# A change to a kernel

A Trainium2 kernel in raw Bass. Each change is traced through the code before it is run; then its result is given, and at the end why.

## The inputs

From the reference program:

~~~python
D_MODEL = 2048
BATCH = 1
SEQ = 256
DEPTH = 2
CTX_LEN = 256
GRID_W = 64
D_MIX = D_MODEL
D_CONV = D_MIX // 2
D_RET = D_MIX - D_CONV
RET_HEADS = 8
RET_HEAD_DIM = D_RET // RET_HEADS
CONV_WIDTH = 3
CHUNK = 128
D_IN = 4 * D_CONV + 4 * D_RET
ROPE_BASE = 10000.0
RET_DECAY_OFFSET = 5.0
EPS = 1e-6
DEPTH_2 = 1
HEAD_DIM = 128
MIX_WIDTH = D_MODEL
N_HEADS_TOTAL = MIX_WIDTH // HEAD_DIM
N_HEADS_SB = N_HEADS_TOTAL // 2
N_HEADS_DIL = N_HEADS_TOTAL - N_HEADS_SB
SB_WIDTH = N_HEADS_SB * HEAD_DIM
DIL_WIDTH = N_HEADS_DIL * HEAD_DIM
IN_WIDTH = 3 * (SB_WIDTH + DIL_WIDTH)
IN_SPLITS = (SB_WIDTH, 2 * SB_WIDTH, 3 * SB_WIDTH, 3 * SB_WIDTH + DIL_WIDTH, 3 * SB_WIDTH + 2 * DIL_WIDTH)
D_FF = -(-8 * D_MODEL // (3 * 256)) * 256
PLI_DIM = 256
BLOCK = 128
DIL_GROUPS = ((128, 1), (512, 4), (2048, 16))
NUM_BUCKETS = 32
MAX_DISTANCE = 2048
RMS_EPS = 1e-6
_first_inputs = second_inputs
_narrow_inputs = second_inputs
_drawn_inputs = setup_inputs
def setup_inputs(seed=0):
    out = dict(first_inputs(seed))
    for name, value in second_inputs(seed + 1).items():
        if name != "x":
            out[name + "_2"] = value
    return out
def setup_inputs(seed=0):
    import zlib
    import numpy as np
    out = dict(_drawn_inputs(seed))
    spreads = {}
    factors = {}
    for name, (base, spread) in spreads.items():
        noise = np.random.default_rng([zlib.crc32(name.encode()), seed]).standard_normal(out[name].shape)
        drawn = base * np.exp(spread * noise) if base else spread * noise
        out[name] = jnp.asarray(drawn.astype(out[name].dtype))
    for name, factor in factors.items():
        out[name] = (out[name] * factor).astype(out[name].dtype)
    return out
~~~

## The kernel

This version passes the check below. Parts that the changes do not touch are left out, as marked.

~~~python
import numpy as np
import concourse.bass as bass
import concourse.mybir as mybir
from contextlib import ExitStack, contextmanager
P = 128
D = 2048
KT = D // P
TOK = 256
HALF = 1024
HEADS = 8
FF = 5632
FKT = FF // P
EPS = 1e-6
SLOTS = 4
LEAD = 3
SIDE_SLOTS = 2
# ... lines 17 to 24 left out
BASE, SHAPE = {}, {}
# ... lines 26 to 75 left out
    earlier = (key < q).astype(np.float32).reshape(P, 512)
    earlier = np.concatenate([earlier[:, 0:256], earlier[:, 384:512]], 1)
# ... lines 78 to 131 left out
def build(nc, a, out):
# ... lines 133 to 139 left out
    with top:
        X = sb(top, "X", [P, 4 * D])
# ... lines 142 to 157 left out
        first = ExitStack()
# ... lines 159 to 220 left out
        h_hi = sb(block2, "h_hi", [P, KT * 256], F32R)
        h_lo = sb(block2, "h_lo", [P, KT * 256], F32R)
# ... lines 223 to 225 left out
        f_hi = sb(ffn, "f_hi", [P, FKT * 256], F32R)
        f_lo = sb(ffn, "f_lo", [P, FKT * 256], F32R)
# ... lines 228 to 241 left out
        main = [top.enter_context(nc.psum_tensor(f"main{i}", [P, 512], F32)) for i in range(4)]
        aux = [top.enter_context(nc.psum_tensor(f"aux{i}", [P, 512], F32)) for i in range(4)]
        S = {}
# ... lines 245 to 250 left out
        hi_split, lo_split = sem("hi_split"), sem("lo_split")
        eaten = sem("eaten")
        a_in = [sem(f"a_in{i}") for i in range(2)]
        x_cols = [sem(f"x_cols{i}") for i in range(4)]
        free_a, free_d = sem("free_a"), sem("free_d")
        for n in ("side_col half_a half_d side_used side_sum side_T loads_c loads_p act_chain dve_chain pool_chain "
                  "consts lgx lgd cx cz csplit a_hi_split a_lo_split a_eaten sq_done sq_used x_scaled md_c md_T md_d mg_s mg_d mg_w mg_in mg1_in norm_sum norm_root norm_rstd xs_a xs_d tmp_a tmp_d "
                  "wide_in xT_ready h_hi_ready h_ready cv_y cv_q cv_done cf_s cf_q cf_r y_scaled "
# ... lines 259 to 265 stand in the diff
        amat = lambda n: maskd[:, 768 + ATTN_MATS.index(n) * P:768 + (ATTN_MATS.index(n) + 1) * P]
        wd = lambda n: wide[:, WIDE.index(n) * 512:(WIDE.index(n) + 1) * 512]
        wd3 = lambda n: wd(n).rearrange("p (b q) -> p b q", b=2)
        col = lambda n, j=0: cols[:, ds(COLS[n] + j, 1)]
        colv = lambda n, w: cols[:, COLS[n]:COLS[n] + w]
        x3 = X[:, :].rearrange("p (t d) -> p t d", t=4)
        rr = X[:, 2 * D:4 * D].rearrange("p (t d) -> p t d", t=2)
        y_of = [X[:, :].rearrange("p (k n) -> p k n", n=512),
                X[:, 2 * D:4 * D].rearrange("p (k n) -> p k n", n=256)]
        tokens = [4, 2]
        by_act = {"in0_conv", "in0_ret", "in1_conv", "in1_ret", "sb", "dil", "out2", "ffn_down", "gate"}
        done_a, done_d, na, nd = {}, {}, 1, 1
        for name, c, per, w in PHASES:
            done_a[name], done_d[name] = na, nd
# ... lines 280 to 290 left out
        def chunk_end(name, c):
            if name == "in0_conv":
                return BASE[name] + c * SHAPE[name][1]
            return BASE[name] + (c + 1) * SHAPE[name][1]
        xs4 = [qk[:].rearrange("p t n -> p (t n)"), qT[:], kT[:], dtmp[:]]
        def conv_bank(L, par, i):
            return (main[i], 0) if L == 0 else (main[2 * par + i % 2], 256 * (i // 2))
        def conv_psum(L, par, i):
            bank, c0 = conv_bank(L, par, i)
            return bank[:, c0:c0 + tokens[L] * P]
# ... lines 301 to 307 left out
        def prep_index(n):
            return {1: 2, 3: 3, 5: 4, 7: 5}[n]
        def norm_groups(k):
            return {0: (0, 1), 2: (2,), 4: (3,)}.get(k, ())
        def norm_bank(T, kg, kk):
            if T == 4:
                return aux[kk], 0
            return aux[2 * (kg % 2) + kk // 2], 256 * (kk % 2)
        out_head = [{0: ["r0"], 1: ["r1", "c"], 2: ["r2", "r3"], 3: ["r4", "r5", "g"], 4: ["r6"], 5: ["r7"], 6: ["s"], 7: []},
                    {0: ["r0"], 1: ["r1"], 2: ["r2", "r3"], 3: ["r4"], 4: ["r5", "r6"], 5: ["r7"], 6: ["s"], 7: []}]
        def run_out_head(L, k, ret, split, side, gate):
            for what in out_head[L][k]:
                if what[0] == "r":
                    ret(int(what[1]))
                elif what == "s":
                    split(7)
                elif what == "c":
# ... lines 325 to 336 left out
        def last_head(front, back, split, k):
# ... lines 338 to 359 left out
        def _(sp):
# ... lines 361 to 403 left out
            for c in range(4):
                for t in range(2):
                    sp.wait_ge(s["gt_x"], 2 * c + t + 1)
                    sp.dma_start(out[t * P:(t + 1) * P, c * 512:(c + 1) * 512], x3[:, t, c * 512:(c + 1) * 512]).then_inc(s["stored"], 16)
            sp.wait_ge(s["stored"], 128)
        @block.gpsimd
        def _(pool):
# ... lines 411 to 471 left out
            pool.wait_ge(s["fin_x"], 8)
            pool.dma_start(mixrow[:], a["rows"][1, :].partition_broadcast(P)).then_inc(s["mix_in"], 16)
            pool.wait_ge(s["eaten"], chunk_end("ffn_up", 21))
            pool.dma_start(frow[:], a["rows"][2, :].partition_broadcast(P)).then_inc(s["fr_in"], 16)
            pool.wait_ge(s["eaten"], chunk_end("ffn_down", 2) + 13)
            pool.dma_start(ptok[:], a["pT"]).then_inc(s["pt_in"], 16)
        @block.scalar
        def _(act):
# ... lines 480 to 483 left out
            def split(p, slot, w=1024):
                if isinstance(p, int) and p >= PIECES:
                    return
                act.wait_ge(raw_in[slot], 16 * ((p - slot) // SLOTS) + 16 if isinstance(p, int) else 4 * (p - slot) + 16)
                if not (isinstance(p, int) and p < SLOTS):
                    act.wait_ge(eaten, p - SLOTS + 1)
                A(w_hi[:, slot, 0:w], raw[:, slot, 0:w], ACT.Copy).then_inc(hi_split, 1)
# ... lines 491 to 515 left out
            def side_columns(chunk):
# ... lines 517 to 519 left out
                for v in range(vectors):
                    bank = aux[side_bank[chunk]] if vectors == 1 else aux[2 + v]
                    for j in range(4):
                        ins = A(side_junk, bank[:, j * P:(j + 1) * P], ACT.Copy, accum_out=side_cols[:, v, j:j + 1])
# ... lines 524 to 543 left out
            def norm_xs(m, kg):
                if kg > 0:
                    act.wait_ge(s["xT_ready"], m - 8)
# ... lines 547 to 549 left out
            def norm_step(n, L, A_cols, B_cols, kg):
                m = 8 + kg
                if kg == 0:
                    act.wait_ge(s["norm_rstd"], n + 1)
                    norm_xs(m, 0)
                    act.wait_ge(s["consts"], 5)
                act.wait_ge(s["xT_ready"], m - 7)
                act.wait_ge(s["h_ready"], m)
                for kk in range(2):
                    for b in range(2):
                        ins = A(u[:, kk, b * 256:(b + 1) * 256], aux[kk][:, b * 256:(b + 1) * 256], ACT.Identity,
                                scale=A_cols(b, 4 * kg + kk), bias=B_cols(b, 4 * kg + kk))
                ins.then_inc(s["tmp_a"], 1)
                if kg < 3:
                    norm_xs(m + 1, kg + 1)
                act.wait_ge(s["tmp_a"], m + 1)
                act.wait_ge(s["tmp_d"], m + 1)
                A(act_hi[:, kg * 2048:(kg + 1) * 2048], u[:].rearrange("p t n -> p (t n)"), ACT.Copy).then_inc(s["h_hi_ready"], 1)
            a_layer = lambda b, kt: mod_a[:, b, kt:kt + 1]
            b_layer = lambda b, kt: (modT[:, b, kt:kt + 1] if L == 0 else sideT[:, b, 16 + kt:17 + kt])
            xf = [qT, kT]
            def mix_group(kg, k):
                if k == 2:
                    act.wait_ge(s["x_grp"], kg + 1)
# ... lines 574 to 577 left out
                    ins.then_inc(s["fin_sq"], 1)
                if k == 4:
                    act.wait_ge(s["xT_ready"], 5 + kg)
                    for kk in range(4):
                        kt = 4 * kg + kk
                        bank, c0 = norm_bank(2, kg, kk)
                        ins = A(mix_hi[:, kt * 256:(kt + 1) * 256], bank[:, c0:c0 + 256], ACT.Copy, scale=mix_a[:, kt:kt + 1])
                    ins.then_inc(s["h_hi_ready"], 1)
            def prepare(n, A_cols, k, groups=None):
# ... lines 587 to 596 stand in the diff
                    act.wait_ge(s["x_grp"], 4 * j + kg + 1)
                    for t in range(2):
                        ch.link(A(xs2[:, t, :], x3[:, t, kg * 512:(kg + 1) * 512], ACT.Square, accum_out=ssq[:, t, kg:kg + 1]))
                if k == 5:
                    act.sem_inc(s["pre_sq"], 1)
                if k == 6:
                    norm_root(n, 2)
            def conv(L, e, par, k):
                W = tokens[L] * P
                if k == 0:
                    act.wait_ge(eaten, chunk_end(f"in{L}_conv", e))
                    act.wait_ge(s["cv_done"], 8 * L + e + 1)
                    A(qT[:, 0:W], conv_psum(L, par, 0), ACT.Copy).then_inc(s["half_a"], 1)
                    A(scores[:, 1024:1536][:, 0:W], conv_psum(L, par, 2), ACT.Silu).then_inc(free_a, 1)
# ... lines 611 to 613 left out
            def ret(L, e, k):
                T = tokens[L]
                if k == 0:
                    act.wait_ge(s["rt_y"], 8 * L + e + 1)
                    for t in range(0, 4, 2):
                        act.wait_ge(s["bank_done"], banks[f"in{L}_ret"] + 3 * e + t + 1)
                        lo, n = (128, 256) if t >= T else (0, 512)
                        ins = A(u[:, t, lo:lo + n], main[t][:, lo:lo + n], ACT.Copy)
                        if t == 0:
                            ins.then_inc(s["half_a"], 1)
                    ins.then_inc(free_a, 1)
                if k == 1:
                    act.wait_ge(free_d, done_d[f"in{L}_ret"] + e + 1)
                    act.wait_ge(free_a, done_a[f"in{L}_ret"] + e + 1)
# ... lines 628 to 647 left out
            def branch(j, L):
                W = tokens[L] * P
                if j < 7:
                    act.wait_ge(eaten, BASE[f"in{L}_ret"] + 57 + (j if L == 0 else j // 2))
# ... lines 652 to 658 left out
            def out_layer(L, e, k):
# ... lines 660 to 665 left out
                if k == 2:
                    act.sem_inc(s["out_sq"], 1)
            def early_heads(j):
                act.wait_ge(s["a_y"], 2 * j + 3)
                A(o_hi[:, ds(512 * j, 512)], X[:, ds(2 * D + 512 * j, 512)], ACT.Copy).then_inc(s["p_hi_ready"], 1)
            def front(name, e, par, k):
                n = e + (8 if name == "dil" else 0)
                if k == 0:
                    act.wait_ge(s["norm_rstd"], 4)
                    act.wait_ge(s["bank0_done"], n + 1)
                    A(u2s[:, par, 0, :], main[2 * par][:, 0:384], ACT.Copy, scale=scale_h[:, 0:1]).then_inc(free_a, 1)
# ... lines 677 to 686 left out
                elif k == 4:
                    act.wait_ge(s["d_L"], e + 1)
                    ch.link(A(t2[:, 0:256], t1[:, 0:256], ACT.Exp, bias=rmax[:, 0:1], accum_out=rsums[:, par, 0:1]))
                    ch.link(A(t2[:, 256:384], t1[:, 256:384], ACT.Exp, bias=rmax[:, 1:2], accum_out=rsums[:, par, 1:2]))
                    act.sem_inc(s["d_p"], 1)
            def back(name, e, par, k):
# ... lines 693 to 696 left out
                if k == 4:
                    act.wait_ge(s["a_o"], n + 1)
                    if name == "dil":
                        act.wait_ge(s["d_r"], e + 1)
                    for t in range(2):
                        sc = rsums[:, par, t:t + 1] if name == "dil" else 1.0
                        ch.link(A(hjunk[:], aux[3][:, t * P:(t + 1) * P], ACT.Square, scale=sc, accum_out=hsq[:, t:t + 1]))
                    A(hroot[:], hsq[:], ACT.Sqrt, bias=col("eps"), scale=1.0 / P).then_inc(s["a_sq"], 1)
            def plain_out(name, e, par, k):
                if k == 0:
                    act.wait_ge(free_a, done_a[name] + e)
                    act.wait_ge(eaten, chunk_end(name, e))
# ... lines 709 to 715 stand in the diff
                    act.wait_ge(s["f_g"], e + 1)
                    A(fs, fs, ACT.Silu).then_inc(s["f_s"], 1)
                if k == 2:
                    act.wait_ge(s["f_p"], e + 1)
                    pause()
                    A(f_hi[:, ds(e * 512, 512)], ff, ACT.Copy).then_inc(s["f_hi"], 1)
            def gate(e, par, k):
                if k == 0:
                    act.wait_ge(s["norm_rstd"], 8)
                    act.wait_ge(eaten, chunk_end("gate", e))
                    if e > 0:
                        act.wait_ge(s["gt_x"], 2 * e)
                    for t in range(2):
                        ins = A(sig[:, t, :], main[2 * par + t][:, :], ACT.Sigmoid, scale=scale_h[:, t:t + 1])
                    ins.then_inc(free_a, 1)
            def first_affine(kg, half):
                n = 2 * kg + half
                kt = 2 * n
                act.wait_ge(s["consts"], kg + 1)
                act.wait_ge(s["x_scaled"], kt + 1)
                if n > 1:
                    act.wait_ge(s["h_ready"], n - 1)
                for b in range(2):
                    ins = A(u[:, 2 * half, b * 256:(b + 1) * 256], X[:, kt * 512 + b * 256:kt * 512 + (b + 1) * 256], ACT.Identity,
                            scale=mod_a[:, b, kt:kt + 1], bias=modT[:, b, kt:kt + 1])
                ins.then_inc(s["tmp_a"], 1)
            def first_high(kg, half):
# ... lines 743 to 745 left out
                A(act_hi[:, n * 1024:(n + 1) * 1024], u[:, 2 * half:2 * half + 2, :].rearrange("p t n -> p (t n)"), ACT.Copy).then_inc(s["h_hi_ready"], 1)
            def mod_copy(i):
                act.wait_ge(eaten, 8 * i + 8)
# ... lines 749 to 753 left out
            act.sem_inc(free_a, 1)
# ... lines 755 to 761 left out
            for p in range(LEAD):
                split(p, p)
            for q in range(LAST - LEAD):
# ... lines 765 to 779 left out
                split(q + LEAD, (q + LEAD) % SLOTS)
# ... lines 781 to 845 left out
            def proj_out(k):
                act.wait_ge(eaten, BASE["proj"] + k + 1)
# ... lines 848 to 854 left out
            first = BASE["proj"] + LEAD
# ... lines 856 to 868 left out
        def _(dve):
            ch = Chain(dve, s["dve_chain"])
            V = nc.vector
            def split(p, slot, w=1024):
                if isinstance(p, int) and p >= PIECES:
                    return
                dve.wait_ge(hi_split, p + 1)
                V.tensor_tensor(out=w_lo[:, slot, 0:w], in0=raw[:, slot, 0:w], in1=w_hi[:, slot, 0:w].bitcast(F32), op=ALU.subtract).then_inc(lo_split, 1)
            def phase(name, head, epi, last=False):
                chunks, per, _ = SHAPE[name]
                base = BASE[name]
                def body(c, cs, step):
                    for k in range(per):
                        step(k)
                        last = name == "in0_ret" and isinstance(c, int) and c == 7
# ... lines 884 to 914 left out
            def side_piece(chunk, k):
# ... lines 916 to 921 left out
                for j in range(2):
                    for v in range(vectors):
                        to = side_acc[:, chunk % 2 if vectors == 1 else v, :]
                        w, cs = side_raw[:, k % SIDE_SLOTS, j * 512:(j + 1) * 512], cvec[:, 4 * k + 2 * j + v:4 * k + 2 * j + v + 1]
                        if k == 0 and j == 0:
                            ins = V.tensor_scalar(out=to, in0=w, scalar1=cs, scalar2=None, op0=ALU.mult)
                        else:
                            ins = V.scalar_tensor_tensor(out=to, in0=w, scalar=cs, in1=to, op0=ALU.mult, op1=ALU.add)
# ... lines 930 to 946 left out
            def layer_step(L, A_cols, B_cols, kg):
# ... lines 948 to 950 left out
                dve.wait_ge(s["xT_ready"], m - 7)
                for kk in range(2, 4):
                    for b in range(2):
                        ins = V.tensor_scalar(out=u[:, kk, b * 256:(b + 1) * 256], in0=aux[kk][:, b * 256:(b + 1) * 256],
                                              scalar1=A_cols(b, 4 * kg + kk), scalar2=B_cols(b, 4 * kg + kk), op0=ALU.mult, op1=ALU.add)
# ... lines 956 to 959 left out
                dve.wait_ge(s["h_hi_ready"], m + 1)
                cs = slice(kg * 2048, (kg + 1) * 2048)
                V.tensor_tensor(out=act_lo[:, cs], in0=u[:].rearrange("p t n -> p (t n)"), in1=act_hi[:, cs].bitcast(F32), op=ALU.subtract).then_inc(s["h_ready"], 1)
                dve.wait_ge(s["h_ready"], m + 1)
            def norm_step(n, T, tmp, hi, lo, A_cols, B_cols, kg):
                m = 4 * prep_index(n) + kg
                dve.wait_ge(s["xT_ready"], m - 7)
                dve.wait_ge(s["h_hi_ready"], m + 1)
                for kk in range(4):
                    kt = 4 * kg + kk
                    bank, c0 = norm_bank(T, kg, kk)
                    for b in range(T // 2):
                        src = bank[:, c0 + b * 256:c0 + b * 256 + 256]
                        sl = slice(kt * T * P + b * 256, kt * T * P + b * 256 + 256)
                        if B_cols:
                            ch.link(V.tensor_scalar(out=tmp[:, b * 256:b * 256 + 256], in0=src, scalar1=A_cols(b, kt), scalar2=B_cols(b, kt), op0=ALU.mult, op1=ALU.add))
                            ins = V.tensor_tensor(out=lo[:, sl], in0=tmp[:, b * 256:b * 256 + 256], in1=hi[:, sl].bitcast(F32), op=ALU.subtract)
                        else:
                            ins = V.scalar_tensor_tensor(out=lo[:, sl], in0=src, scalar=A_cols(b, kt), in1=hi[:, sl].bitcast(F32), op0=ALU.mult, op1=ALU.subtract)
                        if kk < 3 or b < T // 2 - 1:
                            ch.link(ins)
                ins.then_inc(s["h_ready"], 1)
                dve.wait_ge(s["h_ready"], m + 1)
            a_layer = lambda b, kt: mod_a[:, b, kt:kt + 1]
            b_layer = lambda b, kt: (modT[:, b, kt:kt + 1] if L == 0 else sideT[:, b, 16 + kt:17 + kt])
            xf = [qT, kT]
            def mix_group(kg, k):
                if k == 1:
                    if kg == 0:
                        dve.wait_ge(s["gate_row"], 16)
                    else:
                        dve.wait_ge(s["fin_sq"], kg)
                    cs = slice(kg * 512, (kg + 1) * 512)
                    for t in range(2):
                        ins = V.tensor_tensor(out=xf[t][:], in0=x3[:, t, cs], in1=gates[:, 1, cs], op=ALU.mult)
                    ins.then_inc(s["x_grp"], 1)
                if k == 5:
                    norm_step(3, 2, None, mix_hi, mix_lo, lambda b, kt: mix_a[:, kt:kt + 1], None, kg)
            def early_heads(j):
                dve.wait_ge(s["p_hi_ready"], 17 + j)
                V.tensor_tensor(out=o_lo[:, ds(512 * j, 512)], in0=X[:, ds(2 * D + 512 * j, 512)], in1=o_hi[:, ds(512 * j, 512)].bitcast(F32),
# ... lines 1001 to 1009 stand in the diff
                    split(first, first % SLOTS)
                    x_group(1)
                    low(0)
                    split(first + 1, (first + 1) % SLOTS)
                    x_group(2)
                    low(1)
                    split(first + 2, (first + 2) % SLOTS)
                    x_group(3)
                    split(first + 3, (first + 3) % SLOTS)
                elif k == 0:
# ... lines 1020 to 1029 left out
                if k == 6:
                    dve.wait_ge(s["pre_sq"], prep_index(n) - 3)
                    norm_sum(n, 2, scale_h)
            def conv(L, e, par, k):
# ... lines 1034 to 1037 left out
                if k == 0:
                    dve.wait_ge(eaten, chunk_end(f"in{L}_conv", e))
# ... lines 1040 to 1049 left out
                if k == 4:
# ... lines 1051 to 1053 left out
                    dve.wait_ge(free_a, done_a[f"in{L}_conv"] + e + 1)
# ... lines 1055 to 1060 left out
            def ret(L, e, k):
# ... lines 1062 to 1064 left out
                if k == 0:
                    for t in (1, 3):
                        if t == 1:
                            dve.wait_ge(s["bank_done"], banks[f"in{L}_ret"] + 3 * e + 2)
                        else:
                            dve.wait_ge(eaten, chunk_end(f"in{L}_ret", e))
                        lo, w = (128, 256) if t >= T else (0, 512)
                        ins = V.tensor_copy(out=u[:, t, lo:lo + w], in_=main[t][:, lo:lo + w])
# ... lines 1073 to 1076 left out
                    dve.wait_ge(free_a, done_a[f"in{L}_ret"] + e + 1)
                    ch.link(V.tensor_tensor(out=qk[:], in0=u[:, 0:2, 0:256], in1=wd3("cos"), op=ALU.mult))
                    halves = lambda ap: ap.rearrange("p t (a h f) -> p t a h f", a=4, h=2)
                    src, dst, sn = halves(u[:, 0:2, 0:256]), halves(rot), halves(wd3("sin"))
# ... lines 1081 to 1122 left out
            def split_step(n, hi, lo, src, W, k):
                dve.wait_ge(s["p_hi_ready"], 8 * n + k + 1)
                V.tensor_tensor(out=lo[:, 2 * k * W:2 * (k + 1) * W], in0=src(k), in1=hi[:, 2 * k * W:2 * (k + 1) * W].bitcast(F32), op=ALU.subtract).then_inc(s["p_lo_ready"], 1)
# ... lines 1126 to 1130 left out
            def out_layer(L, e, par, k):
                T = tokens[L]
                if k == 0:
                    if L == 1:
                        dve.wait_ge(eaten, chunk_end(f"out{L}", e))
                    dve.wait_ge(s["mg_in"] if L == 0 else s["mg1_in"], 32 if L == 0 else 16)
                    for t in range(T):
                        gt = gates[:, t // 2, ds(512 * e, 512)]
                        if L == 0:
                            dve.wait_ge(s["bank_done"] if t < 3 else eaten, banks["out0"] + 3 * e + t + 1 if t < 3 else chunk_end("out0", e))
                        ins = V.tensor_tensor(out=u[:, t, :], in0=main[(2 * par if L else 0) + t][:, :], in1=gt, op=ALU.mult)
# ... lines 1142 to 1150 left out
            def front(name, e, par, k):
                n = e + (8 if name == "dil" else 0)
                if k == 0:
                    dve.wait_ge(eaten, chunk_end(name, e))
                    V.tensor_scalar(out=u2s[:, par, 1, :], in0=main[2 * par + 1][:, 0:384], scalar1=scale_h[:, 1:2], scalar2=None, op0=ALU.mult).then_inc(free_d, 1)
                if name == "sb":
                    neg = maskd[:, 0:384]
                    if k == 4:
# ... lines 1159 to 1164 left out
                        ch.link(V.scalar_tensor_tensor(out=t3[:], in0=aux[1][:, 0:384], scalar=P ** -0.5, in1=t2[:], op0=ALU.mult, op1=ALU.subtract))
                else:
                    if k == 3:
# ... lines 1168 to 1173 left out
                        V.tensor_reduce(out=rmax[:, 1:2], in_=t1[:, 256:384], axis=AX.X, op=ALU.max, negate=True).then_inc(s["d_L"], 1)
                    if k == 6:
                        dve.wait_ge(s["d_pT"], e + 1)
                        V.tensor_copy(out=aT[:, 0:384], in_=aux[2][:, 0:384]).then_inc(s["a_aT"], 1)
                        dve.wait_ge(s["d_p"], e + 1)
                        V.reciprocal(out=rsums[:, par, :], in_=rsums[:, par, :]).then_inc(s["d_r"], 1)
                        dve.wait_ge(s["d_r"], e + 1)
            def back(name, e, par, k):
# ... lines 1182 to 1188 left out
                if k == 5:
                    dve.wait_ge(s["a_sq"], n + 1)
                    ch.link(V.reciprocal(out=hr[:], in_=hroot[:]))
                    if name == "dil":
                        ch.link(V.tensor_tensor(out=hr[:], in0=hr[:], in1=rsums[:, par, :], op=ALU.mult))
                    for t in range(2):
                        ins = V.tensor_scalar(out=on[:, t, :], in0=aux[3][:, t * P:(t + 1) * P], scalar1=hr[:, t:t + 1], scalar2=None, op0=ALU.mult)
                    ins.then_inc(s["a_n"], 1)
                if k == 7:
                    dve.wait_ge(s["a_yT"], n + 1)
                    V.tensor_scalar(out=y_of[1][:, ds(n, 1), :].rearrange("p a n -> p (a n)"), in0=aux[0][:, 0:256], scalar1=col("head", n), scalar2=None,
                                    op0=ALU.mult).then_inc(s["a_y"], 1)
# ... lines 1201 to 1214 stand in the diff
                blocks = lambda ap: ap.rearrange("p (b n) -> p b n", b=2)
                inv = inv_row[:].unsqueeze(1).to_broadcast([P, 2, 256])
                if k == 0:
                    dve.wait_ge(eaten, chunk_end("ffn_up", e))
                    V.tensor_tensor(out=blocks(fs), in0=blocks(main[2 * par][:, :]), in1=inv, op=ALU.mult).then_inc(s["f_g"], 1)
                    V.tensor_tensor(out=blocks(ff), in0=blocks(main[2 * par + 1][:, :]), in1=inv, op=ALU.mult).then_inc(free_d, 1)
                if k == 1:
                    dve.wait_ge(free_d, done_d["ffn_up"] + e + 1)
                    dve.wait_ge(s["f_s"], e + 1)
                    V.tensor_tensor(out=ff, in0=ff, in1=fs, op=ALU.mult).then_inc(s["f_p"], 1)
                if k == 2:
                    dve.wait_ge(s["f_hi"], e + 1)
                    sl = ds(e * 512, 512)
                    V.tensor_tensor(out=f_lo[:, sl], in0=ff, in1=f_hi[:, sl].bitcast(F32), op=ALU.subtract).then_inc(s["f_lo"], 1)
                    dve.wait_ge(s["f_lo"], e + 2)
            def up_start(k):
                prepare(5, ln("ffnpre"), residual, k)
                if k == 6:
                    for t in range(2):
                        ins = V.tensor_scalar(out=diag[t], in0=mat("ident"), scalar1=scale_h[:, t:t + 1], scalar2=None, op0=ALU.mult)
                    ins.then_inc(s["inv_d"], 1)
                if k == 7:
                    dve.wait_ge(s["inv_T"], 1)
                    V.tensor_copy(out=inv_row[:], in_=aux[0][:, 0:256]).then_inc(s["inv_in"], 1)
                    dve.wait_ge(s["inv_in"], 1)
            def gate(e, par, k):
                if k == 0:
                    dve.wait_ge(free_a, done_a["gate"] + e + 1)
# ... lines 1243 to 1245 left out
                    for t in range(2):
                        xt = x3[:, t, ds(512 * e, 512)]
                        V.tensor_tensor(out=xt, in0=xt, in1=sig[:, t, :], op=ALU.add).then_inc(s["gt_x"], 1)
                    dve.wait_ge(s["gt_x"], 2 * e + 2)
                    dve.sem_inc(free_d, 1)
            for n in ("side_T", "cv_done", "rt_y", "rt_sT", "a_y", "f_lo"):
# ... lines 1252 to 1258 left out
            V.tensor_tensor(out=parts[:, :, 2:4], in0=pairs, in1=parts[:, :, 0:2].bitcast(F32), op=ALU.subtract).then_inc(s["csplit"], 1)
            for p in range(LEAD):
                split(p, p)
            def turned(i):
                kg, first = i // 2, 16 if i % 2 == 0 else 0
# ... lines 1264 to 1267 left out
                to = modT[:, :, first + 4 * kg:first + 4 * kg + 4]
                bias_cols = cols[:, COLS["bmod0"] + first + 4 * kg:COLS["bmod0"] + first + 4 * kg + 4].unsqueeze(1).to_broadcast([P, 2, 4])
# ... lines 1270 to 1276 left out
            def first_affine(kg, half):
                n = 2 * kg + half
                kt = 2 * n + 1
                dve.wait_ge(s["consts"], kg + 1)
                dve.wait_ge(s["x_scaled"], kt + 1)
                for b in range(2):
                    ins = V.tensor_scalar(out=u[:, 2 * half + 1, b * 256:(b + 1) * 256], in0=X[:, kt * 512 + b * 256:kt * 512 + (b + 1) * 256],
                                          scalar1=mod_a[:, b, kt:kt + 1], scalar2=modT[:, b, kt:kt + 1], op0=ALU.mult, op1=ALU.add)
                ins.then_inc(s["tmp_d"], 1)
            def a_split(j):
                dve.wait_ge(s["a_hi_split"], j + 1)
                V.tensor_tensor(out=a_lo[:, j % 2, :], in0=a_raw[:, j % 2, :], in1=a_hi[:, j % 2, :].bitcast(F32), op=ALU.subtract).then_inc(s["a_lo_split"], 1)
            def first_low(kg, half):
                n = 2 * kg + half
                dve.wait_ge(s["tmp_d"], n + 1)
                dve.wait_ge(s["h_hi_ready"], n + 1)
                cs = slice(n * 1024, (n + 1) * 1024)
                V.tensor_tensor(out=act_lo[:, cs], in0=u[:, 2 * half:2 * half + 2, :].rearrange("p t n -> p (t n)"), in1=act_hi[:, cs].bitcast(F32),
                                op=ALU.subtract).then_inc(s["h_ready"], 1)
# ... lines 1296 to 1326 left out
            def start_layer1():
# ... lines 1328 to 1331 left out
                dve.wait_ge(s["out_sq"], 4)
# ... lines 1333 to 1361 left out
            ln = lambda name: (lambda b, kt: col(name, kt))
            def sb_start(k):
# ... lines 1364 to 1366 left out
                if k == 5:
                    dve.wait_ge(s["out_sq"], 8)
                    norm_sum(2, 2, rstd)
                    dve.wait_ge(s["fin_sq"], 4)
# ... lines 1371 to 1378 left out
            def final_x(t, first):
                xt = x3[:, t, ds(first, 512)]
                V.scalar_tensor_tensor(out=xt, in0=xt, scalar=rstd[:, t:t + 1], in1=gates[:, 1, ds(first, 512)], op0=ALU.mult, op1=ALU.mult).then_inc(s["fin_x"], 1)
            def sb_step(e, par, k):
                head_steps(front, back, "sb", e, par, k)
                if k == 6:
# ... lines 1385 to 1387 left out
                    elif par == 1:
# ... lines 1389 to 1393 left out
                    dve.wait_ge(s["bT5"], 16 * P // 8)
                head_steps(front, back, "dil", e, par, k)
                if k in (2, 5) and par == 0 and not isinstance(e, int):
                    early_heads(e - 2 if k == 2 else e - 1)
            phase("sb", sb_start, sb_step)
            phase("dil", lambda k: head_steps(front, back, "sb", 7, 1, k), dil_step)
            dve.wait_ge(s["fin_x"], 8)
            dve.wait_ge(s["mix_in"], 16)
# ... lines 1402 to 1407 stand in the diff
            def down_step(e, par, k):
                if e == 0 and k == 0:
                    dve.wait_ge(s["fr_in"], 16)
                plain_out("ffn_down", frow, e, par, k)
                if isinstance(e, int) and e == 2 and k == 18:
                    dve.wait_ge(s["px_h"], 1)
# ... lines 1414 to 1419 stand in the diff
            gate(3, 1, 0)
        @block.tensor
        def _(pe):
            ch = Chain(pe, s["act_chain"])
            mm = nc.tensor.matmul
            tr = lambda o, i: nc.tensor.transpose(o, i, mat("ident"))
            def piece(name, c, cs, k, parts, tw):
                chunks, per, w = SHAPE[name]
                slot = (BASE[name] + (c if isinstance(c, int) else cs) * per + k) % SLOTS
# ... lines 1429 to 1431 left out
                if k == 0 and not by_bank:
# ... lines 1433 to 1435 left out
                    if by_last:
                        pe.wait_ge(free_a, done_a[name] - (1 if by_last in by_act else 0))
                    else:
                        pe.wait_ge(free_a, (done_a[name] + c - back) if name in by_act else done_a[name])
# ... lines 1440 to 1442 left out
                for t, (bank, c0, c1, stat) in enumerate(parts):
                    if name in ("sb", "dil") and k == per - 1 and t == 1:
                        ins.then_inc(s["bank0_done"], 1)
                    if name in banks and k == per - 1 and t > 0:
                        ins.then_inc(s["bank_done"], 1)
                    if k == 0 and by_bank:
# ... lines 1449 to 1451 left out
                        elif t % 2 == 0:
                            pe.wait_ge(s["half_a"] if t == 0 else free_a, a0 + before if t == 0 else done_a[name] + before)
                        else:
                            pe.wait_ge(s["half_d"] if t == 1 else free_d, d0 + before if t == 1 else done_d[name] + before)
                    if isinstance(stat, int):
                        hi, lo, step = (h_hi, h_lo, 256) if name == "ffn_up" else (act_hi, act_lo, 512)
                        for j in range(2):
                            kt, w0 = 2 * k + j, j * n + c0
                            for i, (x, w_part) in enumerate(((hi, w_hi), (hi, w_lo), (lo, w_hi))):
                                ins = mm(bank[:, stat:stat + c1], w_part[:, slot, w0:w0 + P], x[:, kt * step:kt * step + c1],
# ... lines 1462 to 1464 left out
                    for j in range(2):
                        hi, lo = stat(2 * k + j)
                        for i, (x, w_part) in enumerate(((hi, w_hi), (hi, w_lo), (lo, w_hi))):
                            ins = mm(bank[:, c0:c1], x, w_part[:, slot, j * n + c0:j * n + c1],
                                     start=(k == 0 and j == 0 and i == 0), stop=(k == per - 1 and j == 1 and i == 2))
                ins.then_inc(eaten, 1)
            def phase(name, head, epi, parts, tw=512, last=False, ready=None):
                chunks, per, w = SHAPE[name]
                def body(c, cs, step):
                    for k in range(per):
                        if k == 0 and name == "in0_conv" and cs > 0:
# ... lines 1476 to 1485 left out
                        if k == 1 and (name == "in0_ret" or name == "in0_conv" and cs > 0):
# ... lines 1487 to 1490 left out
                        piece(name, c, cs, k, parts(cs if paired[name] else 0), tw)
                body(0, 0, head)
                if epi and last:
                    for c in range(1, chunks):
                        body(c, c % 2, lambda k: epi(c - 1, (c - 1) % 2, k))
                elif epi:
# ... lines 1497 to 1505 left out
            def rows(hi, lo, T, blocks):
                def make(t):
                    return lambda kt: tuple(x[:, kt * T * P + t * P:kt * T * P + (t + 1) * P] for x in (hi, lo))
                return [(bank, c0, c1, make(t)) for t, bank, c0, c1 in blocks]
            def gate_turn():
                pe.wait_ge(s["rt_sT"], 9)
                pe.wait_ge(s["side_T"], SIDE_CHUNKS + 1)
                for r, (v, first) in enumerate(((0, 0), (1, 0), (0, 48))):
                    ins = tr(aux[0][0:KT, r * P:(r + 1) * P], sideT[:, v, first:first + KT])
                ins.then_inc(s["mg_s"], 1)
            def side_total(chunk):
                pe.wait_ge(s["side_used"], 8 * chunk + 11)
                for v in range(1 if isinstance(chunk, int) and chunk in only_x else 2):
                    late = isinstance(chunk, int) and chunk in only_x
                    bank, part = (aux[side_bank[chunk]], chunk % 2) if late else (aux[2 + v], v)
                    for j in range(4):
                        ins = tr(bank[:, j * P:(j + 1) * P], side_acc[:, part, j * P:(j + 1) * P])
                ins.then_inc(s["side_sum"], 1)
            def stay_warm(bank, n):
                for _ in range(n):
# ... lines 1526 to 1541 stand in the diff
                ins.then_inc(s["xT_ready"], 1)
            def norm_head(n, T, xs, before, warm):
                def step(k):
                    for kg in norm_groups(k):
                        if kg == 0:
                            if T == 2:
                                pe.wait_ge(free_a, done_a[before] - (1 if before in ("ffn_up", "gate") else 0))
                                pe.wait_ge(free_d, done_d[before] - 1)
                            stay_warm(main[0] if T == 2 else aux[3], warm[0])
                        norm_T(n, T, xs, kg)
                    if k == 0:
# ... lines 1553 to 1559 stand in the diff
                T = tokens[L]
                n = 8 * L + e
                tok = (2, 3, 0, 1)
                if k == 1:
                    pe.wait_ge(free_a, done_a[f"in{L}_ret"] + e + 1)
                    pe.wait_ge(s["rt_rope"], n + 1)
                    for t in range(T):
                        tr(aux[0][:, t * P:(t + 1) * P], qk[:, t, 0:P] if t < 2 else u[:, t, 0:P])
# ... lines 1568 to 1593 left out
            def front(name, e, par, k):
                n = e + (8 if name == "dil" else 0)
                if k == 1:
                    pe.wait_ge(free_a, done_a[name] + e + 1)
                    pe.wait_ge(free_d, done_d[name] + e + 1)
                    if not (isinstance(n, int) and n == 0):
                        pe.wait_ge(s["a_y"], n)
# ... lines 1601 to 1604 left out
                q, kk = qkT[:, 0:256], qkT[:, 256:512]
                if k == 2:
                    pe.wait_ge(s["a_qk"], n + 1)
                    if name == "sb":
                        mm(aux[1][:, 0:256], kk[:, 0:P], q, start=True, stop=True)
                        ins = mm(aux[1][:, 256:384], kk[:, P:2 * P], q[:, P:2 * P], start=True, stop=True)
                    else:
                        mm(aux[1][:, 0:256], q[:, P:2 * P], kk, start=True, stop=True)
                        ins = mm(aux[1][:, 256:384], q[:, 0:P], kk[:, 0:P], start=True, stop=True)
# ... lines 1614 to 1618 left out
                if k == 6 and name == "dil":
                    pe.wait_ge(s["d_p"], e + 1)
                    for b in range(3):
                        ins = tr(aux[2][:, b * P:(b + 1) * P], t2[:, b * P:(b + 1) * P])
                    ins.then_inc(s["d_pT"], 1)
            def back(name, e, par, k):
                n = e + (8 if name == "dil" else 0)
                if k == 3:
                    pe.wait_ge(s["a_aT"], n + 1)
                    of = {"sb": {0: [(0, 0)], 1: [(0, P), (1, 2 * P)]}, "dil": {0: [(0, 2 * P)], 1: [(0, 0), (1, P)]}}[name]
                    for t in range(2):
                        for i, (b, c0) in enumerate(of[t]):
                            ins = mm(aux[3][:, t * P:(t + 1) * P], aT[:, c0:c0 + P], u2s[:, par, b, 256:384], start=(i == 0), stop=(i == len(of[t]) - 1))
                    ins.then_inc(s["a_o"], 1)
                if k == 7:
                    pe.wait_ge(s["a_n"], n + 1)
                    for t in range(2):
                        ins = tr(aux[0][:, t * P:(t + 1) * P], on[:, t, :])
                    ins.then_inc(s["a_yT"], 1)
# ... lines 1638 to 1650 left out
            def a_bank(j, t):
                sec = (2, 1, 3, 0)[t]
                if t == 0:
                    pe.wait_ge(s["h_ready"], j + 1)
                    pe.wait_ge(s["a_lo_split"], j + 1)
                for i in range(2):
                    kt, w0 = 2 * j + i, i * 512 + sec * P
# ... lines 1658 to 1663 left out
            for q in range(LAST):
# ... lines 1665 to 1672 left out
                for j in range(2):
                    kt = 2 * k + j
# ... lines 1675 to 1677 left out
                ins.then_inc(eaten, 1)
# ... lines 1679 to 1724 left out
            def sb_start(k):
                if k == 3:
                    norm_T(3, 2, None, 3)
                if k % 2 == 0:
                    pe.wait_ge(s["h_ready"], 13 + k // 2)
# ... lines 1730 to 1734 left out
            phase("out2", lambda k: last_head(front, back, nothing, k), lambda e, par, k: None, two(o_hi, o_lo), ready=lambda k: pe.wait_ge(s["p_lo_ready"], 16 + k + 1))
            up_norm = norm_head(5, 2, None, "ffn_up", (18, 6))
            def up_start(k):
                up_norm(k)
                if k == 7:
                    pe.wait_ge(s["inv_d"], 1)
                    for t in range(2):
                        ins = mm(aux[0][:, t * P:(t + 1) * P], mat("ones"), diag[t], start=True, stop=True)
                    ins.then_inc(s["inv_T"], 1)
            up_blocks = lambda par: [(main[2 * par + b // 2], b * P, 256, 256 * (b % 2)) for b in range(4)]
            phase("ffn_up", up_start, lambda e, par, k: None, up_blocks)
            def down_ready(k):
                if k == 21:
                    pe.wait_ge(s["f_lo"], 23)
                elif k == 0:
                    pe.wait_ge(s["f_lo"], 22)
            phase("ffn_down", nothing, lambda e, par, k: None, two(f_hi, f_lo), ready=down_ready)
            def proj(k):
                if k < 2:
                    pe.wait_ge(free_a, done_a["ffn_down"] + 3 + k)
                    pe.wait_ge(free_d, done_d["ffn_down"] + 3 + k)
# ... lines 1756 to 1759 left out
                for t in range(2):
                    for j in range(2):
                        cs = slice(j * 256 + t * P, j * 256 + (t + 1) * P)
# ... lines 1763 to 1765 left out
                ins.then_inc(eaten, 1)
# ... lines 1767 to 1773 left out
            def gate_start(k):
                if k in (2, 4):
                    norm_T(7, 2, None, k // 2 + 1)
                if k % 2 == 0:
                    pe.wait_ge(s["h_ready"], 4 * prep_index(7) + k // 2 + 1)
# ... lines 1779 to 1842 left out
~~~

## The check

Each version is built for the chip and then run in the instruction-level simulator with its race detector on. The run must end, and the outputs must be finite and agree with the reference within bounds. A version can fail by a data race, a semaphore race, a deadlock, NaN or inf, wrong values, a read of memory that it has not written, or a refusal by the build. The simulator fills memory that was never written with NaN and refuses most reads of bytes that still belong to an earlier tile. The race detector takes semaphore waits and drains, with what follows from them, as order. Queue order serves between TensorE's matmuls and transposes, except in the row-tile case below; on another engine it does not order a compute instruction's write after an earlier compute instruction's read, whatever the distance. It also counts as data races, when nothing orders them, two engines on one PSUM bank and 32-partition quadrant, reads included; two matmuls from different row tiles of one tiling mode into one bank and quadrant; and two Pool instructions in which different Q7 cores both read or both write the same 16 partitions, the cores being counted from each operand's start partition. A wait on an engine's compute instruction covers its earlier compute instructions. Most reads of SBUF or PSUM bytes last written under another tensor's name are refused, padding included.

## Change 1, to the kernel above

~~~diff
--- before.py
+++ after.py
@@ -259,7 +259,7 @@
                   "p_hi_ready p_lo_ready rt_dz rt_e rt_ec stats_done msb_read act_pause rt_D rt_rope rt_z rt_T "
                   "rt_qa rt_kd rt_s rt_sT rt_o rt_v rt_sq rt_n rt_yT rt_y out_x x_in gate_row x_grp pre_sq mask_in "
                   "bT bT2 bT3 bT4 bT5 mix_in fr_in pt_in p_ready px_h pj_done bank_done a_T a_qk a_z s_l s_lk s_lat s_s s_e a_aT a_o "
-                  "a_sq a_n a_yT a_y d_L d_p d_pT d_r f_g f_s f_p inv_d inv_T inv_in f_hi f_lo bank0_done fin_sq fin_x gt_x stored out_sq").split():
+                  "a_sq a_n a_yT a_y d_L d_p d_pT d_r f_g f_s f_p inv_d inv_T inv_in f_hi f_lo bank0_done bank0_read bank1_read x_half xT_half hh_half h_half fin_sq fin_x gt_x stored out_sq").split():
             sem(n)
         s = S
         mat = lambda n: mats[:, MATS.index(n) * P:(MATS.index(n) + 1) * P]
@@ -587,10 +587,16 @@
                 j = prep_index(n) - 3
                 for kg in norm_groups(k) if groups is None else groups:
                     m = 4 * prep_index(n) + kg
-                    act.wait_ge(s["xT_ready"], m - 7)
+                    if kg == 0:
+                        act.wait_ge(s["xT_half"], 1 if n == 5 else 2)
+                    else:
+                        act.wait_ge(s["xT_ready"], m - 7)
                     for kk in range(4):
                         kt = 4 * kg + kk
                         bank, c0 = norm_bank(2, kg, kk)
+                        if kg == 0 and kk == 2:
+                            ins.then_inc(s["hh_half"], 1)
+                            act.wait_ge(s["xT_ready"], m - 7)
                         ins = A(h_hi[:, kt * 256:(kt + 1) * 256], bank[:, c0:c0 + 256], ACT.Copy, scale=A_cols(0, kt))
                     ins.then_inc(s["h_hi_ready"], 1)
                 for kg in {1: (0, 1), 3: (2,), 5: (3,)}.get(k, ()):
@@ -709,7 +715,11 @@
                     for t in range(2):
                         pause()
                         to = (maskd[:, 0:512] if t == 0 else qkT[:]) if name == "out2" else xs2[:, t, :]
+                        if t == 1:
+                            act.wait_ge(s["bank1_read"], e + (1 if name == "out2" else 5))
                         ins = A(to, main[2 * par + t][:, :], ACT.Square, accum_out=ssq[:, t, ds(e, 1)])
+                        if t == 0:
+                            ins.then_inc(s["bank0_read"], 1)
                     ins.then_inc(free_a, 1)
             def ffn_up(e, par, k):
                 if k == 0:
@@ -1001,9 +1011,25 @@
                                 op=ALU.subtract).then_inc(s["p_lo_ready"], 1)
             def prepare(n, A_cols, new_x, k):
                 def x_group(kg):
-                    new_x(kg).then_inc(s["x_grp"], 1)
+                    if kg == 0:
+                        new_x(0, 256).then_inc(s["x_half"], 1)
+                        new_x(256, 512).then_inc(s["x_grp"], 1)
+                    else:
+                        new_x(kg * 512, (kg + 1) * 512).then_inc(s["x_grp"], 1)
+                def low_of(kts):
+                    for kt in kts:
+                        bank, c0 = norm_bank(2, kt // 4, kt % 4)
+                        sl = slice(kt * 256, (kt + 1) * 256)
+                        ins = V.scalar_tensor_tensor(out=h_lo[:, sl], in0=bank[:, c0:c0 + 256], scalar=A_cols(0, kt), in1=h_hi[:, sl].bitcast(F32), op0=ALU.mult, op1=ALU.subtract)
+                    return ins
                 def low(kg):
-                    norm_step(n, 2, None, h_hi, h_lo, A_cols, None, kg)
+                    m = 4 * prep_index(n) + kg
+                    if kg == 0:
+                        dve.wait_ge(s["hh_half"], 1 if n == 5 else 2)
+                        low_of((0, 1)).then_inc(s["h_half"], 1)
+                    dve.wait_ge(s["h_hi_ready"], m + 1)
+                    low_of((2, 3) if kg == 0 else range(4 * kg, 4 * kg + 4)).then_inc(s["h_ready"], 1)
+                    dve.wait_ge(s["h_ready"], m + 1)
                 if k == 0 and n == 7:
                     first = BASE["proj"] + LEAD
                     x_group(0)
@@ -1201,14 +1227,16 @@
                     dve.wait_ge(s["a_y"], n + 2)
             def plain_out(name, row, e, par, k):
                 if k == 0:
-                    dve.wait_ge(free_a, done_a[name] + e + 1)
+                    n = e + (0 if name == "out2" else 4)
+                    dve.wait_ge(eaten, chunk_end(name, e))
                     cs = ds(e * 512, 512)
-                    for t in range(2):
-                        ins = V.tensor_tensor(out=rr[:, t, cs], in0=main[2 * par + t][:, :], in1=row[:, cs], op=ALU.mult)
+                    V.tensor_tensor(out=rr[:, 1, cs], in0=main[2 * par + 1][:, :], in1=row[:, cs], op=ALU.mult).then_inc(s["bank1_read"], 1)
+                    dve.wait_ge(s["bank0_read"], n + 1)
+                    ins = V.tensor_tensor(out=rr[:, 0, cs], in0=main[2 * par][:, :], in1=row[:, cs], op=ALU.mult)
                     ins.then_inc(free_d, 1)
-            def residual(kg):
+            def residual(first, last):
                 for t in range(2):
-                    cs = slice(kg * 512, (kg + 1) * 512)
+                    cs = slice(first, last)
                     ins = V.scalar_tensor_tensor(out=x3[:, t, cs], in0=rr[:, t, cs], scalar=rstd[:, t:t + 1], in1=x3[:, t, cs], op0=ALU.mult, op1=ALU.add)
                 return ins
             def ffn_up(e, par, k):
@@ -1402,6 +1430,7 @@
             phase("out2", lambda k: last_head(front, back, early_heads, k),
                   lambda e, par, k: plain_out("out2", mixrow, e, par, k))
             plain_out("out2", mixrow, 3, 1, 0)
+            dve.wait_ge(free_a, done_a["out2"] + 4)
             norm_sum(4, 2, rstd)
             dve.wait_ge(free_d, done_d["ffn_up"])
             phase("ffn_up", up_start, ffn_up)
@@ -1414,6 +1443,7 @@
                     V.tensor_tensor(out=p_lo[:], in0=ptok[:], in1=p_hi[:].bitcast(F32), op=ALU.subtract).then_inc(s["p_ready"], 1)
             phase("ffn_down", lambda k: ffn_up(21, 1, k), down_step)
             down_step(3, 1, 0)
+            dve.wait_ge(free_a, done_a["ffn_down"] + 4)
             norm_sum(6, 2, rstd)
             dve.wait_ge(free_d, done_d["gate"])
             phase("gate", lambda k: prepare(7, ln("pli"), residual, k), gate, last=True)
@@ -1526,16 +1556,23 @@
                     mm(bank[:, 0:P], mat("ident"), mat("ones"), start=True, stop=True)
             def norm_T(n, T, xs, kg):
                 m = 4 * prep_index(n) + kg
+                halves = n > 3 and kg == 0
                 if T == 4:
                     pe.wait_ge(s["xs_a"], m - 7)
                     pe.wait_ge(s["xs_d"], m - 7)
                     pe.wait_ge(s["tmp_a"], m)
                     pe.wait_ge(s["tmp_d"], m)
                 else:
-                    pe.wait_ge(s["x_grp"], m - 11)
+                    if halves:
+                        pe.wait_ge(s["x_half"], 1 if n == 5 else 2)
+                    else:
+                        pe.wait_ge(s["x_grp"], m - 11)
                     pe.wait_ge(s["h_ready"], m - 1 if kg > 0 else m)
                 for kk in range(4):
                     bank, c0 = norm_bank(T, kg, kk)
+                    if halves and kk == 2:
+                        ins.then_inc(s["xT_half"], 1)
+                        pe.wait_ge(s["x_grp"], m - 11)
                     for t in range(T):
                         src = xs[t][:, kk * P:(kk + 1) * P] if T == 4 else x3[:, t, (4 * kg + kk) * P:(4 * kg + kk + 1) * P]
                         ins = tr(bank[:, c0 + t * P:c0 + (t + 1) * P], src)
@@ -1553,7 +1590,11 @@
                         if T == 4:
                             pe.wait_ge(free_d, done_d[before])
                         stay_warm(main[0], warm[1])
-                    if k % 2 == 0:
+                    if k == 0 and n == 5:
+                        pe.wait_ge(s["h_half"], 1)
+                    elif k == 1 and n == 5:
+                        pe.wait_ge(s["h_ready"], 4 * prep_index(n) + 1)
+                    elif k % 2 == 0:
                         pe.wait_ge(s["h_ready"], 4 * prep_index(n) + k // 2 + 1)
                 return step
             def ret(L, e, k):
~~~

### Trace

1. The hunks, in order.
 - Semaphore list: adds `bank0_read`, `bank1_read`, `x_half`, `xT_half`, `hh_half`, `h_half`.
 - ScalarE `prepare`: group 0 is copied to `h_hi` in two halves, waiting on `xT_half` then `xT_ready`, with an increment of `hh_half` between.
 - ScalarE `plain_out`: bank 0 square increments `bank0_read`; bank 1 square waits on `bank1_read`.
 - VectorE `prepare`: `x_group(0)` is split at column 256; `low` no longer calls `norm_step`, and its first half increments `h_half`.
 - VectorE `plain_out`: the `free_a` wait becomes an `eaten` wait, bank 1 is read first, bank 0 after `bank0_read`. `residual` takes column bounds.
 - VectorE after `out2` and after `ffn_down`: a `free_a` wait before `norm_sum`.
 - TensorE `norm_T`: halves for `n > 3 and kg == 0`.
 - TensorE `norm_head`: n=5 waits `h_half` at k=0 and `h_ready` at k=1.

2. Semaphore count. Six names are added; the printed lists hold well over a hundred names but stay clearly below the 256 per core that the Trainium skill's overview gives. The total is not formed exactly, because some declarations are left out.

3. `plain_out` banks, chunk e=0 of `out2`, par 0. ScalarE waits `eaten`, reads `main[0]`, increments `bank0_read` to 1, waits `bank1_read >= 1`, reads `main[1]`, increments `free_a`. VectorE waits `eaten`, reads `main[1]`, increments `bank1_read` to 1, waits `bank0_read >= 1`, reads `main[0]`, increments `free_d`. Each engine's signal precedes its wait, so there is no cycle. Each bank is read by one engine, then by the other behind a completion increment. The PSUM page calls for semaphore guards by bank, reads against reads included, and both hand-overs have one.
 Middle, e=2: needs are 3 and 3. Last of `out2`, e=3, par 1: 4 and 4. `ffn_down` e=0: VectorE `n = 4`, wait 5; ScalarE `e + 5` = 5. Last: 8 and 8. Both counters get four increments per phase, since 2048/512 = 4 chunks.

4. Can one engine running ahead collide? VectorE may be at chunk e+1 reading `main[2*par'+1]` while ScalarE still squares bank 1 of chunk e. Those are banks 1 and 3, so different. Both engines must hand over within every chunk, which bounds the lead. Each semaphore has one incrementing engine, so the n-th increment is always the same instruction.

5. Does the next matmul still wait for both readers? `free_d` used to imply `free_a`, and now it does not: VectorE can finish while ScalarE still reads bank 1. `piece` prints `pe.wait_ge(free_a, (done_a[name] + c - back) if name in by_act else done_a[name])`. `out2` is in `by_act`, and so is `ffn_down`, so ScalarE is awaited explicitly. The companion `free_d` wait falls in left-out lines; it was already needed before, since `free_a` was incremented before VectorE's read, and the VectorE increment remains on that engine's last read.
 Going into `ffn_up`, chunk 0 uses banks 0 and 1, and `done_a[before] - 1` covers chunk 2 of `out2`, which was their last user. Chunk 1 uses banks 2 and 3 and the printed form waits the full `done_a["ffn_up"]`. `proj` waits both `free_a` and `free_d` at `+ 3 + k` for `k < 2`. These suffice.

6. The removed `free_a` wait also ordered VectorE against ScalarE's `ssq` accumulations. The only printed consumer afterwards is `norm_sum(4, 2, rstd)` or `norm_sum(6, 2, rstd)`, each now behind `done_a[...] + 4`. The old wait at e=3 was `done_a + 3 + 1`, the same number. ScalarE's junk outputs `maskd` and `qkT` are also complete by then, before `ffn_up` on VectorE writes `fs` and `ff`.

7. Are the `rr` writes still ordered behind the old readers of `X[:, 2*D:4*D]`? For `out2`, those are the `o_hi` and `o_lo` copies. VectorE's `eaten` wait for chunk 0 follows TensorE's `p_lo_ready` waits up to 16+7+1 = 24, and each low copy waited on its high copy. For `ffn_down`, the old readers are the n=5 `residual` calls; TensorE waited on `x_grp`, and `eaten` carries that. Closed. The later read of `rr` by `residual` follows `dve.wait_ge(free_d, done_d["ffn_up"])` or the `gate` form; the increment is on the t=0 product, and t=1 precedes it on the same engine, which the check counts as covered.

8. Split transposes. For `kg=0`, `norm_bank(2, 0, kk)` gives `aux[0]` at 0 and 256 for kk=0,1 and `aux[1]` for kk=2,3. kk=0,1 read `x3` columns 0..255, exactly what `new_x(0, 256)` wrote before `x_half`. kk=2,3 read 256..511 behind `x_grp`, 1 for the first preparation (m=16, m-11=5 counting the four from `mix_group`) and 9 for n=7 (m=20). `x_grp` still gets one increment per group: 4+4+4. `x_half` is 1 then 2, as waited.
 While TensorE writes `aux[1]`, ScalarE and VectorE touch only `aux[0]`. The cut is at a bank border, so no collision follows.

9. ScalarE to VectorE. At kk=2, `ins` is the kk=1 copy, already bound, so `hh_half` rises after both copies from `aux[0]`. VectorE then reads `aux[0]`, and ScalarE moves on to `aux[1]` only behind `xT_ready`. VectorE reads `aux[1]` only after `h_hi_ready >= m+1`. The dropped `xT_ready` wait in `low` is implied behind `h_hi_ready`, since ScalarE's copies followed it; the first half of group 0 follows `xT_half` through `hh_half`.
 The dropped `ch.link` calls: with no B columns, each op writes its own 256-column slice of `h_lo` and reads nothing produced by its neighbour. The last op's increment covers earlier ones. Both SBUF-side operands start at partition 0.

10. First matmuls of `ffn_up`. Piece k=0 uses `kt = 2 * k + j` = 0,1 of `h_hi` and `h_lo`, which are exactly the slices behind `h_half >= 1`. Piece k=1 uses kt 2,3, behind `h_ready >= 17`. k=2 falls to the even branch and waits 18. Does k=3 need more? It uses kt 6,7 of group 1, covered by 18. For n=7, `gate_start` still waits at k=0 for `h_ready >= 21`, so its `h_half` increment has no needed waiter.

11. Reuse of aux banks: kg=1 uses `aux[2]`, `aux[3]`; kg=2 returns to `aux[0]`, `aux[1]` behind `h_ready >= 4*prep+1`, which comes from VectorE's second half, after both its reads and ScalarE's. Closed.

12. Deadlock in the head: for n=7, VectorE emits both halves of `x_group(0)`, then `x_group(1)`, then `low(0)`; TensorE needs only the former, ScalarE needs TensorE, and `low(0)` needs ScalarE. No arrow points back. For n=5 the order of VectorE's k=0 calls is in left-out lines, but the new waits are on earlier halves of events already required, so they add no later dependency. Later `h_hi` reuse for n=7 is behind a TensorE transpose issued after all `ffn_up` reads.

13. Weighing: no fault was found. The riskiest new access is ScalarE's and VectorE's crossed reads of the two main banks, closed by `dve.wait_ge(s["bank0_read"], n + 1)` and the matching `bank1_read` wait, with `free_a` awaited by TensorE. The remaining risk is in left-out callers of `residual`, `prepare` or the bank waits. The version is expected to pass.

Verdict before the run: it passes the check (chance of passing: 88 in 100).

### Result

The version passed the check.

## Why change 1 passed

A near version failed with a data race:

~~~text
PsumBankConflict: PSUM bank conflict (core 0): Activation READ(main0) and the earlier DVE READ(main0) both use PSUM bank 0, partitions 0-31, and nothing orders them: the earlier instruction is DVE instruction #1848 and engine Activation is only synchronized with DVE instructions through #1845.
Prior Instruction I-7524 : DVE TensorTensor wait:S[eaten]>=512 out=[dt.float32@X_set+4096:[[8192, 128], [1, 512]]] in=[dt.float32@main0_set:[[512, 128], [1, 512]], dt.float32@mixrow_set:[[2048, 128], [1, 512]]] op=AluOpType.mult 
[cut]
~~~

From that version to this one:

~~~diff
--- before.py
+++ after.py
@@ -260,5 +260,5 @@
                   "rt_qa rt_kd rt_s rt_sT rt_o rt_v rt_sq rt_n rt_yT rt_y out_x x_in gate_row x_grp pre_sq mask_in "
                   "bT bT2 bT3 bT4 bT5 mix_in fr_in pt_in p_ready px_h pj_done bank_done a_T a_qk a_z s_l s_lk s_lat s_s s_e a_aT a_o "
-                  "a_sq a_n a_yT a_y d_L d_p d_pT d_r f_g f_s f_p inv_d inv_T inv_in f_hi f_lo bank0_done x_half xT_half hh_half h_half fin_sq fin_x gt_x stored out_sq").split():
+                  "a_sq a_n a_yT a_y d_L d_p d_pT d_r f_g f_s f_p inv_d inv_T inv_in f_hi f_lo bank0_done bank0_read bank1_read x_half xT_half hh_half h_half fin_sq fin_x gt_x stored out_sq").split():
             sem(n)
         s = S
@@ -716,5 +716,9 @@
                         pause()
                         to = (maskd[:, 0:512] if t == 0 else qkT[:]) if name == "out2" else xs2[:, t, :]
+                        if t == 1:
+                            act.wait_ge(s["bank1_read"], e + (1 if name == "out2" else 5))
                         ins = A(to, main[2 * par + t][:, :], ACT.Square, accum_out=ssq[:, t, ds(e, 1)])
+                        if t == 0:
+                            ins.then_inc(s["bank0_read"], 1)
                     ins.then_inc(free_a, 1)
             def ffn_up(e, par, k):
@@ -1224,8 +1228,10 @@
             def plain_out(name, row, e, par, k):
                 if k == 0:
+                    n = e + (0 if name == "out2" else 4)
                     dve.wait_ge(eaten, chunk_end(name, e))
                     cs = ds(e * 512, 512)
-                    for t in range(2):
-                        ins = V.tensor_tensor(out=rr[:, t, cs], in0=main[2 * par + t][:, :], in1=row[:, cs], op=ALU.mult)
+                    V.tensor_tensor(out=rr[:, 1, cs], in0=main[2 * par + 1][:, :], in1=row[:, cs], op=ALU.mult).then_inc(s["bank1_read"], 1)
+                    dve.wait_ge(s["bank0_read"], n + 1)
+                    ins = V.tensor_tensor(out=rr[:, 0, cs], in0=main[2 * par][:, :], in1=row[:, cs], op=ALU.mult)
                     ins.then_inc(free_d, 1)
             def residual(first, last):
~~~

The likeliest break is `plain_out`, where ScalarE squares the same two `main` banks that VectorE multiplies. The message and the PSUM page of the Trainium skill give the rule: two engines on one bank and quadrant must be ordered, reads included.

The original ordered them with `dve.wait_ge(free_a, done_a[name] + e + 1)`. The near version replaced that with the `eaten` wait alone, and both engines began with t = 0. Its message names DVE TensorTensor I-7524, waiting `S[eaten]>=512`, reading `main0_set` and `mixrow_set` and writing `X_set+4096`. That is `rr[:, 0, cs]` of `out2`, chunk 0, since `rr` starts at 2 * D = 4096. The Activation READ(main0) had nothing ordering it behind that instruction.

This version gives ScalarE bank 0 and VectorE bank 1 first. Then `dve.wait_ge(s["bank0_read"], n + 1)` and `act.wait_ge(s["bank1_read"], e + (1 if name == "out2" else 5))` hand them over. At `out2` chunk 0 both thresholds are 1, at `ffn_down` chunk 3 both are 8. Each engine signals before it waits, so no cycle forms. Matmul reuse still waits ScalarE's `free_a`, and `norm_sum` got its own `free_a` wait. A chip run is not run.

The trace in hindsight. The forecast was right. Step 3 decided it, with steps 5 and 6 covering what the removed `free_a` wait had also protected. Recounted: 1 and 1, 3 and 3, 4 and 4, 5 and 5, 8 and 8 in `plain_out`; `x_grp` 5 and 9; `h_ready` 17, 18 and 21. Step 2 rested on an unformed semaphore total, step 5 on the unprinted `free_d` wait in `piece`, step 6 on the unprinted placement of `fs` and `ff`, and step 12 on the unprinted k = 0 order for n = 5. The pass settles these for the check only.

To carry over. When a wait that serialised two engines' reads of a PSUM bank is removed, check that each bank has its own completion hand-over in place of it. Check also that bank reuse and the accumulator outputs the old wait covered are still awaited.
